# A change to a kernel

A Trainium2 kernel in raw Bass. Each change is traced through the code before it is run; then its result is given, and at the end why.

## The inputs

From the reference program:

~~~python
D_MODEL = 1024
BATCH = 1
SEQ = 256
DEPTH = 2
N_MIXERS = 2
N_HEADS = 8
HEAD_DIM = D_MODEL // N_HEADS
DIFF_HALF = HEAD_DIM // 2
MOBA_BLOCK = 256
MOBA_TOPK = 3
Q_BLOCK = 128
D_FF = -(-8 * D_MODEL // (3 * 256)) * 256
N_BUCKETS = 32
MAX_EXACT = N_BUCKETS // 2
MAX_DISTANCE = 2048
N_MOBA_LAYERS = (DEPTH + 1) // 2
N_DIFF_LAYERS = DEPTH // 2
RMS_EPS = 1e-6
NEG_INF = -1e30
DEPTH_2 = 1
D_MIX = D_MODEL
D_POOL = D_MIX // 2
D_LRU = D_MIX - D_POOL
POOL_WINDOWS = (2, 4, 8, 16)
N_POOL_GROUPS = len(POOL_WINDOWS)
POOL_GROUP_WIDTH = D_POOL // N_POOL_GROUPS
LRU_HEADS = 8
LRU_BLOCK = D_LRU // LRU_HEADS
CONV_WIDTH = 4
LRU_C = 8.0
D_FF_2 = 4 * D_MODEL
PLE_DIM = 256
D_IN_PROJ = D_POOL + D_LRU + D_LRU
_drawn_inputs = setup_inputs
def setup_inputs(seed=0):
    out = dict(first_inputs(seed))
    for name, value in second_inputs(seed + 1).items():
        if name != "x":
            out[name + "_2"] = value
    return out
def setup_inputs(seed=0):
    import zlib
    import numpy as np
    out = dict(_drawn_inputs(seed))
    spreads = {}
    factors = {'pool_b_2': 8.0,
     'pool_scale_2': 3.873,
     'conv_b_2': 8.0,
     'gate_a_b_2': 64.0,
     'gate_x_b_2': 64.0,
     'norm_ple_g_2': 36.693,
     'b_ple_gate_2': 200.0}
    for name, (base, spread) in spreads.items():
        noise = np.random.default_rng([zlib.crc32(name.encode()), seed]).standard_normal(out[name].shape)
        drawn = base * np.exp(spread * noise) if base else spread * noise
        out[name] = __import__('jax').numpy.asarray(drawn.astype(out[name].dtype))
    for name, factor in factors.items():
        out[name] = (out[name] * factor).astype(out[name].dtype)
    return out
~~~

## The kernel

This version passes the check below. Parts that the changes do not touch are left out, as marked.

~~~python
import math
from contextlib import ExitStack
import numpy as np
import concourse.bass as bass
from concourse import mybir
F32 = mybir.dt.float32
F32R = mybir.dt.float32r
BF16 = mybir.dt.bfloat16
ACT = mybir.ActivationFunctionType
ALU = mybir.AluOpType
AX_X = mybir.AxisListType.X
P = 128
# ... lines 13 to 21 left out
D_FF = -(-8 * D // (3 * 256)) * 256
N_BUCKETS = 32
MAX_EXACT = N_BUCKETS // 2
MAX_DISTANCE = 2048
EPS = 1e-6
NEG_INF = -1e30
LAMBDA_INIT = 0.8 - 0.6 * math.exp(-0.3 * 1)
D_MIX_HALF = D // 2
CT = D_MIX_HALF // P
POOL_WINDOWS = (2, 4, 8, 16)
MAX_WINDOW = max(POOL_WINDOWS)
CONV = 4
LRU_C = 8.0
LRU_BLOCK = 64
D_FF_2 = 4 * D
PLE = 256
RAW = 3
RING = 4
SLAB = 2048
FRONT, BACK = slice(0, SLAB // 2), slice(SLAB // 2, SLAB)
PAIRS = HEADS // 2
FF_CHUNKS = D_FF // 256
UP_CHUNKS = D_FF_2 // 256
PER_LAYER = 3 * PAIRS + KT // 2 + 3 * FF_CHUNKS
ATTN = [l * PER_LAYER for l in range(DEPTH)]
OPROJ = [a + 3 * PAIRS for a in ATTN]
FFN = [o + KT // 2 for o in OPROJ]
MIX_IN = DEPTH * PER_LAYER
MIX_OUT = MIX_IN + 6
MLP = MIX_OUT + 4
PLE_PROJ = MLP + 2 * UP_CHUNKS
PLE_GATE = PLE_PROJ + 1
N_SLABS = PLE_GATE + 4
SH_A, SC_A, G_A, SH_F, SC_F, G_F = range(6)
ADA_RING = 3
FFN_MODS = (SH_A, SC_A, SH_F)
SLOT_GF, SLOT_COLS, SLOT_GA = 0, 1, 2
MISC = 3
FF_ACC = [4, 5, 6, 7]
OP_ACC = [[0, 1, 4, 7], [1, 2, 4, 7]]
FF_FIRST = [acc[0:2] for acc in OP_ACC]
FF_GATE = [2, 0]
FF_UP = [first[0] for first in FF_FIRST]
FF_FREE = [first[1] for first in FF_FIRST]
QK_TOKENS, QK_TURNED = [4, 5], [6, 7]
LRU_TOKENS, LRU_TURNED, RSTD_BANK = [2, 3], [4, 5], 6
UP_TOKENS, UP_TURNED = [0, 3], [1, 0]
PROJ_BANKS = [0, 1, 2, 3]
TURN = [[4, 5, 6, 7], [2, 3, 5, 6], [0, 1, 2, 3], [0, 3, 5, 6], [0, 1, 4, 5], [1, 2, 4, 5], [4, 5, 6, 7]]
BY_TILE = [(0, 0), (0, 1), (1, 0), (1, 1)]
BY_HALF = [(0, 0), (1, 0), (0, 1), (1, 1)]
T_BASE = [0, 2, 6, 10, 14, 18, 22]
ROW_C = 6 * DEPTH * KT
ROW_SUBLN = ROW_C + KT
ROWS_A = ROW_SUBLN + 1
R_NORM, R_MIX, R_MLP, R_PLE, R_CONV_W, R_CONV_B, R_GA_B, R_GX_B, R_L, R_POOL_B, R_POOL_S = (
    0, 64, 72, 80, 88, 104, 108, 112, 116, 120, 124)
N_VECTORS = 11
N_LATE = 6
LRUC_STEPS = 17
FIRST_TWO = (SC_A, SH_A)
ADA = [(0, FIRST_TWO[m // 4], m % 4, (m + 1) % 3, m // 4) for m in range(8)]
ADA += [(0, G_A + c3, kp, c3, c3) for kp in range(4) for c3 in range(3)]
ADA += [(l, g, kp, j % 3, SLOT_COLS if l else SLOT_GF) for j, (l, g, kp) in enumerate(
    [(l, g, kp) for i, later in enumerate(FFN_MODS)
     for l, g, kp in [(1, later, kp) for kp in range(4)] + [(0, G_F, i)]] + [(0, G_F, 3)])]
ADA += [(1, g, kp, (kp + 1) % 2, slot) for g, slot in ((G_A, SLOT_GA), (SC_F, SLOT_COLS), (G_F, SLOT_GF)) for kp in range(4)]
FIRST_MODS = 8
TURN_CHUNKS = (3, 5, 8)
ADA_LATER, ADA_GA, ADA_SCF, ADA_GF = 20, 36, 40, 44
BY_TENSOR = ((5, 1), (7, 1))
def summed(m, k=0):
    return 2 * m + k - sum(block < (m, k) for block in BY_TENSOR)
def ada_after(m):
    if m < ADA_LATER:
        return 3 + m - FIRST_MODS
    if m < ADA_GA + 2:
        return FFN[0] + 3 * ((m - ADA_LATER) // 2 + 1) + 2 + m % 2
    a, f = ATTN[1], FFN[1]
    return (a, a + 2, a + 7, a + 9, a + 11, a + 12, f + 2, f + 5, f + 9, f + 12)[m - ADA_GA - 2]
def ada_turn(m):
    return sum(ADA[i][3] == ADA[m][3] for i in range(FIRST_MODS, m + 1))
def ada_last(m):
# ... lines 105 to 111 stand in the diff
TWO_LOADS += [FFN[l] + 3 * chunk - 1 + h for l in range(DEPTH) for chunk in range(FF_CHUNKS) if by_token(l, chunk)
              for h in range(2)]
WIDE = 32
class Slab:
    def __init__(self, first):
        self.first = first
    def __add__(self, k):
        return Slab(self.first + k)
    @property
    def raw_place(self):
        return self.first % RAW
    @property
    def loads(self):
        return sum(2 if i in TWO_LOADS else 1 for i in range(self.raw_place, self.first + 1, RAW))
    @property
    def place(self):
        return self.first % RING
    @property
    def bank(self):
        return self.first % 3
    def plus(self, k):
        return self.first + k
def bucket(n):
    if n < MAX_EXACT:
        return n
    f = np.float32
    large = MAX_EXACT + int(np.log(f(n) / f(MAX_EXACT)) / f(math.log(MAX_DISTANCE / MAX_EXACT))
                            * f(N_BUCKETS - MAX_EXACT))
    return min(large, N_BUCKETS - 1)
def bucket_runs():
    runs, j = [], 0
    while j < S:
        b, e = bucket(S - 1 - j), j
        while e < S and bucket(S - 1 - e) == b:
            e += 1
        runs.append((j, e, b))
        j = e
    return runs
def build(nc, x, c, rel_bias, ada_w, ada_b, norm_g, moba_w_qkv, moba_w_o, diff_w_qkv, diff_w_o, diff_lambda,
          diff_subln_g, ffn_w_in, ffn_w_out, p_2, norm_mix_g_2, w_in_2, pool_w_2, pool_b_2, pool_scale_2,
          conv_w_2, conv_b_2, gate_a_w_2, gate_a_b_2, gate_x_w_2, gate_x_b_2, lru_L_2, w_out_2, norm_mlp_g_2,
          w_up_2, w_down_2, norm_ple_g_2, w_ple_gate_2, b_ple_gate_2, w_ple_proj_2, norm_final_g_2, out):
    V, A, T, G = nc.vector, nc.scalar, nc.tensor, nc.gpsimd
    ds = bass.ds
    LINE = 3 * P
    line_dram = nc.dram_tensor("bias_line", (HEADS, LINE), F32, kind="Internal").ap()
    with ExitStack() as ctx:
        def sb(name, shape, dt=F32):
            return ctx.enter_context(nc.sbuf_tensor(name, shape, dt))
        def sem(name):
            return ctx.enter_context(nc.semaphore(name))
        raw = sb("raw", [P, RAW, SLAB])
        w_hi = sb("w_hi", [P, RING, SLAB], F32R)
        w_lo = sb("w_lo", [P, RING, SLAB], F32R)
        ada_raw = sb("ada_raw", [P, ADA_RING - 1, 2, D])
        ada_sum = sb("ada_sum", [P, 3, D])
        xt = sb("xt", [P, ST, D])
        yg = sb("yg", [P, ST, D])
        grow = sb("grow", [P, D])
        h_hi = sb("h_hi", [P, KT, S], F32R)
        h_lo = sb("h_lo", [P, KT, S], F32R)
        o_hi = sb("o_hi", [P, KT, S], F32R)
        o_lo = sb("o_lo", [P, KT, S], F32R)
        silu_g = sb("silu_g", [P, 2, S])
        hid = sb("hid", [P, 2, S])
        hid_hi = sb("hid_hi", [P, 2, S], F32R)
        hid_lo = sb("hid_lo", [P, 2, S], F32R)
        qkv = sb("qkv", [P, 3, 2, S])
        bias = sb("bias", [P, HEADS, S])
        prob = sb("prob", [P, 4, LINE])
        pt = sb("pt", [P, 2, LINE])
        tabA = sb("tabA", [P, P])
        tabB = sb("tabB", [P, P])
        ident = sb("ident", [P, P])
        ones = sb("ones", [P, P])
        ones_r = sb("ones_r", [P, P], F32R)
        zeros = sb("zeros", [P, 512], BF16)
        diag = sb("diag", [P, ST, P])
        c_act = sb("c_act", [P, KT])
        mods = sb("mods", [P, 12, KT])
        gain = sb("gain", [P, 4, KT])
        rstd = sb("rstd", [P, S])
# ... lines 194 to 304 left out
        silu_ready, hid_ready, hid_hi_ready, hid_lo_ready = (
            sem(n) for n in ("silu_ready", "hid_ready", "hid_hi_ready", "hid_lo_ready"))
# ... lines 307 to 352 left out
        def _(sp):
# ... lines 354 to 421 left out
            for l in range(DEPTH):
# ... lines 423 to 433 left out
                for j in range(FF_CHUNKS - 1):
                    n = Slab(FFN[l] + 2 + 3 * j)
                    if by_token(l, j + 1):
# ... lines 437 to 442 left out
                load(Slab(FFN[l] + 3 * FF_CHUNKS - 1), rows(ffn_w_out[l], FF_CHUNKS - 1), as_rows)
# ... lines 444 to 489 left out
        def _(pool):
# ... lines 491 to 500 left out
            G.affine_select(out=ident[:], in_=ident[:], compare_op=ALU.not_equal, fill=1.0, base=0,
# ... lines 502 to 528 left out
        def _(pe):
# ... lines 530 to 718 left out
            for l in range(DEPTH):
# ... lines 720 to 827 left out
                def down(n, chunks, parts, meanwhile=None):
                    pe.wait_ge(hid_lo_ready, chunks)
                    row_slab(n, FF_ACC, hidden_parts(parts), chunks == base + 1, meanwhile)
# ... lines 831 to 848 left out
                def turn_hid(chunk):
                    pe.wait_ge(tile_hid, turned_chunks(l, chunk))
                    pe.wait_ge(hid_ready, base + chunk + 1)
# ... lines 852 to 856 left out
                base = FF_CHUNKS * l
# ... lines 858 to 861 left out
                pe.wait_ge(hid_ready, base + 1)
# ... lines 863 to 868 left out
                down(n + 2, base + 1, 0)
                for chunk in range(2, FF_CHUNKS - 1):
                    n = Slab(FFN[l] + 3 * chunk - 1)
                    if by_token(l, chunk):
                        gate_up_tokens(n, base + chunk)
                    else:
                        gate_up(n, base + chunk)
                    if chunk == FF_CHUNKS - 2:
                        pe.wait_ge(mod_ready, 7)
                        pe.wait_ge(hid_lo_ready, base + chunk)
                        spread_row((FF_GATE[l], MISC), 2 * l + 1)
                    turns = l == 0 and chunk in TURN_CHUNKS
                    if turns:
                        i = TURN_CHUNKS.index(chunk)
                        pe.wait_ge(ada_lo_ready, i + 1)
                        pe.wait_ge(mod_ready, i + 4)
                    def inside(quarter):
                        if turns:
                            reduce_two(quarter)
                        if by_token(l, chunk) and quarter == 1:
                            turn_hid(chunk)
                    down(n + 2, base + chunk, (chunk - 1) % 2, inside)
                chunk = FF_CHUNKS - 1
                n = Slab(FFN[l] + 3 * chunk - 1)
                gate_up(n, base + chunk)
                pe.wait_ge(hid_lo_ready, base + chunk)
                row_last_two(n + 2, FF_ACC, hidden_parts((chunk - 1) % 2), hidden_parts(chunk % 2),
                             lambda: pe.wait_ge(hid_lo_ready, base + chunk + 1),
# ... lines 897 to 934 left out
            H0 = DEPTH * FF_CHUNKS
# ... lines 936 to 991 left out
        def _(act):
# ... lines 993 to 1107 left out
            for l in range(DEPTH):
# ... lines 1109 to 1201 left out
                def gated(n, bank):
                    act.wait_ge(slab_done, n.plus(1))
                    A.activation(silu_g[:], ps[:, bank].rearrange("p (o s) -> p o s", o=2), ACT.Silu)\
                        .then_inc(silu_ready, 1)
                def gated_tokens(t):
# ... lines 1207 to 1210 left out
                    A.activation(silu_g[:, t], ps[:, FF_FIRST[l][t], 0:256], ACT.Silu).then_inc(silu_ready, 1)
                def gated_tile(chunk, n, t):
                    if t == 0:
                        act.wait_ge(tile_done, turned_chunks(l, chunk))
# ... lines 1215 to 1217 left out
                def turned_hi(chunk, parts):
                    act.wait_ge(hid_turned, turned_chunks(l, chunk))
# ... lines 1220 to 1224 left out
                base = FF_CHUNKS * l
# ... lines 1226 to 1232 left out
                for chunk in range(1, FF_CHUNKS):
                    n = Slab(FFN[l] + 3 * chunk - 1)
                    split_hi(n + 3)
                    if chunk == FF_CHUNKS - 2:
                        gate_hi(2 * l + 1)
                    if by_token(l, chunk):
# ... lines 1239 to 1244 left out
                    if l == 0 and chunk in TURN_CHUNKS:
                        i = TURN_CHUNKS.index(chunk)
# ... lines 1247 to 1249 left out
                    if chunk < FF_CHUNKS - 1:
                        split_hi(n + 5)
                    if by_token(l, chunk):
                        turned_hi(chunk, chunk % 2)
                    else:
                        hidden_hi(base + chunk + 1, chunk % 2)
                    if chunk == FF_CHUNKS - 1:
                        split_hi(n + 5)
                last = FFN[l] + 3 * FF_CHUNKS - 1
# ... lines 1259 to 1350 left out
            H0 = DEPTH * FF_CHUNKS
# ... lines 1352 to 1417 left out
        def _(dve):
# ... lines 1419 to 1612 left out
            for l in range(DEPTH):
# ... lines 1614 to 1674 left out
                                               op1=ALU.subtract).then_inc(o_ready, 1)
                def heads_normalised(j):
                    dve.wait_ge(head_rms, j)
                    V.reciprocal(hrs[:], hrms[:]).then_inc(head_rstd, 1)
                    dve.wait_ge(head_rstd, j)
                    V.tensor_tensor(hid[:].rearrange("p a (b d) -> p (a b) d", b=ST),
                                    ps[:, MISC].rearrange("p (u d) -> p u d", u=4),
                                    hrs[:].rearrange("p (u o) -> p u o", o=1).to_broadcast([P, 4, P]), ALU.mult)\
                        .then_inc(head_scaled, 1)
                def pair(j, n, first):
                    pairs = j + PAIRS * l
                    heads_before = slice(2 * j - 2, 2 * j)
                    if l and first:
                        split_lo(n + 2)
                        lambda_sum()
                        split_lo(n + 3)
                        ada(ADA_GA + 2)
                        biased(pairs + 1, 0)
                        split_lo(n + 4)
                        normalised(pairs + 1, 1)
                        split_lo(n + 5)
                        ada(ADA_GA + 3)
                        return
                    if first:
                        split_lo(n + 2)
                    if l == 0:
                        ada(FIRST_MODS + 3 * j)
                    split_lo(n + 3)
                    if l == 0:
                        ada(FIRST_MODS + 3 * j + 1)
                    if j == PAIRS - 1:
                        gate_lo(2 * l)
                    if l:
                        biased(pairs + 1, 2 * j)
                        heads_normalised(j)
                    split_lo(n + 4)
                    if l == 0:
                        dve.wait_ge(bias_loaded[j], 16)
                    if l == 0 and not first:
                        heads_low(pairs, heads_before)
                    if l == 0:
                        biased(pairs + 1, 2 * j)
                        ada(FIRST_MODS + 3 * j + 2)
                    else:
                        ada(ADA_SCF + (0, 2, 3)[j - 1])
                    normalised(pairs + 1, j + 1)
                    if l:
                        heads_low(pairs, heads_before)
                    split_lo(n + 5)
                    if l and j == 1:
                        ada(ADA_SCF + 1)
                for j in range(PAIRS):
                    pair(j, Slab(ATTN[l] + 3 * j), j == 0)
                pairs = PAIRS * (l + 1)
                n = Slab(OPROJ[l])
                split_lo(n + 3)
                gate_row(2 * l, (5, 6), (3, 9)[l])
                if l:
                    split_lo(n + 4)
                    heads_normalised(PAIRS)
                heads_low(pairs, slice(6, 8))
                if l == 0:
                    split_lo(n + 4)
                if l == 0:
                    dve.wait_ge(ada_reduced, 4)
                    mod(SH_F, ps[:, 2, 0:KT * WIDE:WIDE])
                    mod(SC_F, ps[:, 2, KT * WIDE:2 * KT * WIDE:WIDE])
                    gain_of(1, 4)
                else:
                    dve.wait_ge(ada_reduced, 10)
                    mod(6 + SC_F, ps[:, 0, 0:KT * WIDE:WIDE])
                    gain_of(3, 8)
                split_lo(n + 5)
                post_norm(2 * l, OP_ACC[l], gain[:, 2 * l + 1], 2 + 2 * l, 6 * l + SH_F)
                base = FF_CHUNKS * l
                def hidden(chunk):
                    at = chunk - base
                    dve.wait_ge(silu_ready, chunk + l + 1 - turned_chunks(l, at - 1))
                    dve.wait_ge(slab_done, n.plus(2))
                    dve.wait_ge(hid_lo_ready, chunk - 1)
                    V.tensor_tensor(hid[:], silu_g[:], ps[:, FF_UP[l]].rearrange("p (o s) -> p o s", o=2),
                                    ALU.mult).then_inc(hid_ready, 1)
                def hidden_tokens(t):
                    dve.wait_ge(silu_ready, base + l + t + 1)
                    V.tensor_tensor(hid[:, t], silu_g[:, t], ps[:, FF_FIRST[l][t], 256:512], ALU.mult)\
                        .then_inc(hid_ready if t else tok_ready, 1)
                def hidden_tile(chunk, n, t):
                    dve.wait_ge(tile_silu, 2 * turned_chunks(l, chunk) - 1 + t)
                    if t:
                        dve.wait_ge(slab_done, n.plus(2))
                    elif by_token(l, chunk - 1):
                        dve.wait_ge(hid_turned, turned_chunks(l, chunk - 1))
                    else:
                        dve.wait_ge(hid_lo_ready, base + chunk)
                    V.tensor_tensor(hid[:, t], silu_g[:, t], ps[:, FF_FIRST[l][t], 256:512], ALU.mult)\
                        .then_inc(hid_ready if t else tile_hid, 1)
                def turned_lo(chunk, parts):
                    hi, lo = hidden_parts(parts)
                    dve.wait_ge(hid_hi_ready, base + chunk + 1)
                    V.tensor_tensor(lo, ps[:, FF_GATE[l]].rearrange("p (o s) -> p o s", o=2), hi.bitcast(F32),
                                    ALU.subtract).then_inc(hid_lo_ready, 1)
                def hidden_lo(chunk, parts):
                    hi, lo = hidden_parts(parts)
                    dve.wait_ge(hid_hi_ready, chunk)
                    V.tensor_tensor(lo, hid[:], hi.bitcast(F32), ALU.subtract)\
                        .then_inc(hid_lo_ready, 1)
                n = Slab(FFN[l])
                split_lo(n + 2)
                hidden_tokens(0)
                split_lo(n + 3)
                hidden_tokens(1)
                split_lo(n + 4)
                dve.wait_ge(hid_hi_ready, base + 1)
                V.tensor_tensor(hidden_parts(0)[1], ps[:, MISC].rearrange("p (o s) -> p o s", o=2),
                                hidden_parts(0)[0].bitcast(F32), ALU.subtract).then_inc(hid_lo_ready, 1)
                for chunk in range(1, FF_CHUNKS):
                    n = Slab(FFN[l] + 3 * chunk - 1)
                    last = chunk == FF_CHUNKS - 1
                    m = ADA_LATER + 2 * (chunk - 1)
                    if last:
                        gate_row(2 * l + 1, (FF_GATE[l], MISC), (8, 11)[l])
                    split_lo(n + 3)
                    if l == 0 and not last:
                        ada(m)
                    if l and chunk <= KT // 2:
                        ada(ADA_GF + chunk - 1)
                    elif l and chunk == KT // 2 + 1:
                        decay()
                    if not last:
                        split_lo(n + 4)
                    if chunk == FF_CHUNKS - 2:
                        gate_lo(2 * l + 1)
                    if l == 0 and chunk in TURN_CHUNKS:
                        i = TURN_CHUNKS.index(chunk)
                        dve.wait_ge(ada_hi_ready, i + 1)
                        V.tensor_tensor(ada_lo, ada_sum[:, SLOT_COLS], ada_hi.bitcast(F32), ALU.subtract)\
                            .then_inc(ada_lo_ready, 1)
                    if last:
                        split_lo(n + 4)
                    if by_token(l, chunk):
                        hidden_tile(chunk, n, 0)
                        hidden_tile(chunk, n, 1)
                    else:
                        hidden(base + chunk + 1)
                    if last:
                        hidden_lo(base + chunk + 1, chunk % 2)
                    split_lo(n + 5)
                    if l == 0 and chunk in TURN_CHUNKS:
                        dve.wait_ge(ada_lo_ready, i + 1)
                    if l == 0 and not last:
                        ada(m + 1)
                    if by_token(l, chunk):
                        turned_lo(chunk, chunk % 2)
                    elif not last:
                        hidden_lo(base + chunk + 1, chunk % 2)
                    if l == 0 and chunk in TURN_CHUNKS:
                        dve.wait_ge(ada_reduced, i + 5)
                        mod(6 + FFN_MODS[i], ps[:, MISC, 0:2 * KT:2])
                        if i == 1:
                            gain_of(2, 6)
                if l == 0:
                    dve.wait_ge(lam_loaded, 16)
                    V.tensor_tensor(lam_prod[:], lam_in[:, 0:4:2], lam_in[:, 1:4:2], ALU.mult).then_inc(lam_step, 1)
                    V.tensor_scalar(lruc[:, 0], tabB[:, R_L:R_L + CT], -1.0, None, ALU.mult).then_inc(lruc_step, 1)
                    V.tensor_scalar(subln[:], tabA[:, ROW_SUBLN:ROW_SUBLN + 1], 1.0 - LAMBDA_INIT, None, ALU.mult)
                    dve.wait_ge(lam_step, 1)
                    V.tensor_reduce(lam_s[:, 0:2], lam_prod[:], AX_X, ALU.add).then_inc(lam_step, 1)
# ... lines 1842 to 1970 left out
            H0 = DEPTH * FF_CHUNKS
# ... lines 1972 to 2105 left out
~~~

## The check

Each version is built for the chip and then run in the instruction-level simulator with its race detector on. The run must end, and the outputs must be finite and agree with the reference within bounds. A version can fail by a data race, a semaphore race, a deadlock, NaN or inf, wrong values, a read of memory that it has not written, or a refusal by the build. The simulator fills memory that was never written with NaN and refuses most reads of bytes that still belong to an earlier tile.

## Change 1, to the kernel above

~~~diff
--- before.py
+++ after.py
@@ -105,9 +105,9 @@
     return max(i for i in range(m) if ADA[i][3] == ADA[m][3])
 LAST = [(0, 0, 512, 0), (1, 0, 512, 1), (0, 512, 1024, 2), (1, 512, 768, 3), (1, 768, 1024, 4)]
 def by_token(l, chunk):
-    return l == 1 and 2 <= chunk < FF_CHUNKS - 2
+    return 2 <= chunk < FF_CHUNKS - 2 and (l == 1 or chunk not in TURN_CHUNKS)
 def turned_chunks(l, chunk):
-    return sum(by_token(l, i) for i in range(chunk + 1))
+    return sum(by_token(m, i) for m in range(l + 1) for i in range(FF_CHUNKS if m < l else chunk + 1))
 TWO_LOADS = [first + h for first in (FFN[0], ATTN[1], FFN[1]) for h in range(2)]
 TWO_LOADS += [FFN[l] + 3 * chunk - 1 + h for l in range(DEPTH) for chunk in range(FF_CHUNKS) if by_token(l, chunk)
               for h in range(2)]
@@ -1755,7 +1755,7 @@
                     V.tensor_tensor(hid[:], silu_g[:], ps[:, FF_UP[l]].rearrange("p (o s) -> p o s", o=2),
                                     ALU.mult).then_inc(hid_ready, 1)
                 def hidden_tokens(t):
-                    dve.wait_ge(silu_ready, base + l + t + 1)
+                    dve.wait_ge(silu_ready, base + l - turned_chunks(l, 0) + t + 1)
                     V.tensor_tensor(hid[:, t], silu_g[:, t], ps[:, FF_FIRST[l][t], 256:512], ALU.mult)\
                         .then_inc(hid_ready if t else tok_ready, 1)
                 def hidden_tile(chunk, n, t):
~~~

### Trace

1. Hunks in order.
- `by_token`: layer 0 gains token-major chunks. It selects load layout, `TWO_LOADS`, `gate_up_tokens`, `gated_tile`, `hidden_tile`, `turn_hid`, `turned_hi` and `turned_lo`. It touches `hid`, `silu_g`, layer 0's PSUM banks and `tile_done`, `tile_silu`, `tile_hid`, `hid_turned`.
- `turned_chunks`: becomes cumulative over layers.
- `hidden_tokens`: its `silu_ready` threshold subtracts `turned_chunks(l, 0)`.

2. Sets. `D_FF` is 11*256 = 2816, so `FF_CHUNKS` is 11. Layer 0 takes 2 to 8 without 3, 5, 8: chunks 2, 4, 6, 7. Layer 1 keeps 2 to 8. `turned_chunks(0, 10)` = 4, `turned_chunks(1, 0)` = 4, `turned_chunks(1, 2)` = 5, and the last is 11.

3. `silu_ready`. `gated_tokens` gives two increments per layer, and a plain chunk gives one through `gated`. Token chunks are waited on through `tile_silu`.
- Layer 0: 2 after chunk 0, 3 after chunk 1, 4 after chunk 3, 5 after 5, 6 after 8, 7 after 9, 8 after 10.
- `hidden(base + chunk + 1)` at chunk 3 waits 4 + 0 + 1 - 1 = 4; at chunk 10 it waits 11 + 1 - 4 = 8. Both match.
- Layer 1: `hidden_tokens` waits 11 + 1 - 4 + t + 1 = 9, 10. The old expression would ask for 13, 14, so the hunk is needed.
- Chunk 1 of layer 1 waits 13 + 1 + 1 - 4 = 11 = 8 + 2 + 1. Chunk 10 waits 22 + 2 - 11 = 13; the count is 8 + 2 + 3 = 13. Closed.

4. Tile counters. Are they still right once layer 0 has used them? `2 * turned_chunks(l, chunk) - 1 + t` gives 1, 2 at layer 0 chunk 2; 7, 8 at chunk 7; 9, 10 at layer 1 chunk 2. `hidden_tile` adds one `tile_hid` per token chunk, and `turn_hid` waits `turned_chunks(l, chunk)`: 1 to 4, then 5 to 11. The cumulative definition closes this. The increments of `tile_done`, `tile_silu` and `hid_turned` are in left-out lines.

5. One-per-chunk counters. `hidden_tile` raises `hid_ready` only for t = 1, matching `hidden`; `turned_lo` raises `hid_lo_ready` once, in place of `hidden_lo`. The waits `base + chunk + 1` therefore stay right, and `H0 = DEPTH * FF_CHUNKS` still names 22.

6. Reuse of `hid`. Chunk 3 follows token chunk 2: `hidden` waits `hid_lo_ready` 3, which follows `turned_lo(2)`, hence chunk 2's turn. Chunk 4 follows plain chunk 3: `hidden_tile` takes the else branch and waits `hid_lo_ready` 4, raised by `hidden_lo` after it read `hid`, itself after `hid_hi_ready`. Chunk 7 follows 6 and waits `hid_turned` 3. All three orders close.

7. Reuse of `silu_g`. Could `gated` at chunk 3 overwrite tile 1 still being read? PE's `turn_hid(2)` waits `hid_ready` 3 before chunk 3's `gate_up`, and `gated` waits for `slab_done` of that gate slab. Closed.

8. Banks in layer 0. `FF_FIRST[0]` is [0, 1], `FF_GATE[0]` 2, `FF_UP[0]` 0, `MISC` 3, accumulators 4 to 7. Tiles use 0 and 1, and the turn uses 2. The modulation results read `MISC` only, in excluded chunks. Banks 0 and 1 at chunk 3 are rewritten by `gate_up` after `hidden_tile` reads them. The Trainium skill's PSUM page makes an unordered overlap in one bank and quadrant an error. The wait in `gate_up` is left out; layer 1's 8 to 9 step calls the same function with that shape. Some other users of bank 1 are not printed.

9. Loads. Chunk j + 1 starts at `FFN[l] + 2 + 3 * j`, equal to `FFN[l] + 3 * chunk - 1`, so `TWO_LOADS` and the `by_token(l, j + 1)` branch agree: layer 0 chunk 2 has offsets 5 and 6. `ada_after(20)` and `ada_after(21)` name those same slabs. Layer 1 likewise has hooks at offset 5 (a first half) and 9 (a second). The load bodies are left out.

10. Deadlock? On DVE, chunk 2 runs both tiles, `split_lo(n + 5)`, `ada(21)`, then `turned_lo`. PE's `down(n + 2, 2, ...)` needs `hid_lo_ready` 2 from chunk 1, and its turn needs both tiles, already issued earlier on DVE. ACT's `split_hi(n + 5)` precedes `turned_hi`. Nothing printed makes `ada(21)` wait on `turned_lo(2)`. At chunk 3 the `ada_lo` work stays in its plain path. No printed cycle remains.

11. Weighing. No printed count fails. The riskiest new access is layer 1's first tile read after layer 0's token chunks, closed by `base + l - turned_chunks(l, 0) + t + 1`. The remaining risk lies in left-out bank waits and thresholds that might assume no token chunk in layer 0. The forecast is a pass.

Verdict before the run: it passes the check (chance of passing: 75 in 100).

### Result

The version passed the check.

## Why change 1 passed

A near version deadlocked:

~~~text
DeadlockException: Deadlock detected!
simulate(): machine quiescent with 18 timeline(s) still parked — deadlock:
  core 0 I-10284: parked on SemWait { wait: SyncWait { sync_type: semaphore, id: 96, ant_name: Some("barrier_Pool_Activation_PE_DVE_SP_gather"), wait_mode: sem_ge_imm, wait_value: Some(4), wait_reg: None }, receive_overhead_ns: 8 }
  core 0 I-4088: parked on SemWait { wait: SyncWait { sync_type: semaphore, id: 180, ant_name: Some("tok_ready"), wait_mode: sem_ge_imm, wait_value: Some(4), wait_reg: None }, receive_overhead_ns: 12 }
[cut]
~~~

From that version to this one:

~~~diff
--- before.py
+++ after.py
@@ -108,5 +108,5 @@
     return 2 <= chunk < FF_CHUNKS - 2 and (l == 1 or chunk not in TURN_CHUNKS)
 def turned_chunks(l, chunk):
-    return sum(by_token(l, i) for i in range(chunk + 1))
+    return sum(by_token(m, i) for m in range(l + 1) for i in range(FF_CHUNKS if m < l else chunk + 1))
 TWO_LOADS = [first + h for first in (FFN[0], ATTN[1], FFN[1]) for h in range(2)]
 TWO_LOADS += [FFN[l] + 3 * chunk - 1 + h for l in range(DEPTH) for chunk in range(FF_CHUNKS) if by_token(l, chunk)
@@ -1756,5 +1756,5 @@
                                     ALU.mult).then_inc(hid_ready, 1)
                 def hidden_tokens(t):
-                    dve.wait_ge(silu_ready, base + l + t + 1)
+                    dve.wait_ge(silu_ready, base + l - turned_chunks(l, 0) + t + 1)
                     V.tensor_tensor(hid[:, t], silu_g[:, t], ps[:, FF_FIRST[l][t], 256:512], ALU.mult)\
                         .then_inc(hid_ready if t else tok_ready, 1)
~~~

Layer 0 now has four token-major chunks (2, 4, 6, 7). They are waited on through `tile_silu`, so layer 0 raises `silu_ready` to 8: two from `gated_tokens` and one each from plain chunks 1, 3, 5, 8, 9, 10. Layer 1's `gated_tokens` makes 9 and 10. The wait `base + l - turned_chunks(l, 0) + t + 1` asks for 11 + 1 - 4 + t + 1, which is 9 and 10. It needs the cumulative `turned_chunks`; the per-layer sum would give `turned_chunks(1, 0)` = 0.

In the near version `base + l + t + 1` asks for 13 while at most 10 can arrive before layer 1's later chunks. Those depend on DVE, which is parked in `hidden_tokens(0)` and so never raises its `tok_ready`. The message's wait on `tok_ready` 4 is likely a consumer of that missing increment; the listing is cut and does not name the DVE wait.

The cumulative sum also protects the tile waits: the near version would ask `tile_silu` for 1 at layer 1 chunk 2, already met in layer 0, where 9 is right (not run, as the hang comes first).

The deciding rule comes from the code: the semaphore's threshold must cover the increment that the wait needs, and must not exceed the increments that can arrive while the waiting engine is parked.

On a chip. No chip run of this version is shown, and a pass in the simulator leaves that open.

The trace in hindsight. The forecast was right. Step 3 decided it: 8 after layer 0, then 9 and 10, against 13 and 14 under the old expression, which is the near version's hang. Step 4 gives the other use of the cumulative sum.

Step 10 is false where DVE at chunk 2 runs "`split_lo(n + 5)`, `ada(21)`": `m` is 20 + 2 * (2 - 1) = 22 there, so the call is `ada(23)`. The repeat "Nothing printed makes `ada(21)` wait" has the same error. The other recounted numbers hold.

Steps 4, 8, 9 and 10 leaned on left-out increments, bank waits, load bodies and the `ada` body. The pass settles these doubts for the simulator only.

To carry over. When a change moves chunks in an earlier layer from one semaphore to another, recount every later layer's absolute threshold on both semaphores, and check that helper counts accumulate across layers.
